# A change to a kernel

A Trainium2 kernel in raw Bass. Each change is traced through the code before it is run; then its result is given, and at the end why.

## The inputs

From the reference program:

~~~python
D_MODEL = 1024
BATCH = 1
SEQ = 256
DEPTH = 1
MIX_WIDTH = D_MODEL
CONV_WIDTH = MIX_WIDTH // 2
FFT_WIDTH = MIX_WIDTH - CONV_WIDTH
GROUP_DIM = 64
CONV_HEADS = CONV_WIDTH // GROUP_DIM
FFT_GROUPS = FFT_WIDTH // GROUP_DIM
IN_PROJ_WIDTH = 3 * CONV_WIDTH + FFT_WIDTH
CONV_K = 3
MEM_LEN = 256
XATTN_HEADS = 4
XATTN_HEAD_DIM = D_MODEL // XATTN_HEADS
N_EXPERTS = 32
TOP_K = 4
D_EXPERT = D_MODEL
SWIGLU_LIMIT = 7.0
SWIGLU_ALPHA = 1.702
ROW_BLOCK = 128
EPS = 1e-5
DEPTH_2 = 4
N_MIXERS = 3
ROPE_THETA = 500000.0
EPS_2 = 1e-6
Q_BLOCK = 128
MASK_VALUE = -1e30
A_HEADS = 8
A_HEAD_DIM = D_MODEL // A_HEADS // 2
A_V_DIM = 2 * A_HEAD_DIM
A_ROT = A_HEAD_DIM // 4
B_HEADS = 16
B_Q_RANK = 384
B_KV_RANK = 256
B_NOPE = 64
B_ROPE = 32
B_V = 64
C_GROUPS = ((128, 1), (512, 4), (2048, 16))
C_HEADS = 16
C_HEAD_DIM = 64
C_ROT = C_HEAD_DIM // 4
C_BLOCK = 64
FFN_DIM = -(-8 * D_MODEL // (3 * 256)) * 256
N_A = (DEPTH_2 + 2) // 3
N_B = (DEPTH_2 + 1) // 3
N_C = DEPTH_2 // 3
def setup_inputs(seed=0):
    out = dict(first_inputs(seed))
    for name, value in second_inputs(seed + 1).items():
        if name != "x":
            out[name + "_2"] = value
    return out
def setup_inputs(seed=0):
    import zlib
    import numpy as np
    out = dict(_drawn_inputs(seed))
    spreads = {}
    factors = {'norm_xattn': 8.0,
     'b_gate_up': 3.304,
     'b_down': 2.682,
     'final_norm_2': 2.829,
     'a_lambda_q2_2': 3.265,
     'a_subln_2': 3.262,
     'b_q_norm_2': 8.0,
     'b_kv_norm_2': 8.0}
    for name, (base, spread) in spreads.items():
        noise = np.random.default_rng([zlib.crc32(name.encode()), seed]).standard_normal(out[name].shape)
        drawn = base * np.exp(spread * noise) if base else spread * noise
        out[name] = jnp.asarray(drawn.astype(out[name].dtype))
    for name, factor in factors.items():
        out[name] = (out[name] * factor).astype(out[name].dtype)
    return out
~~~

## The kernel

This version passes the check below. Parts that the changes do not touch are left out, as marked.

~~~python
import math
import numpy as np
import concourse.bass as bass
from concourse import mybir
from contextlib import ExitStack
F32 = mybir.dt.float32
F32R = mybir.dt.float32r
I32 = mybir.dt.int32
ALU = mybir.AluOpType
ACT = mybir.ActivationFunctionType
AX = mybir.AxisListType
D = 1024
S = 256
P = 128
KB = D // P
NT = S // P
# ... lines 17 to 20 left out
TOP = 4
CAP = 64
LEVELS = S // CAP
ITEMS = E + 16
FB = 22
EPS1, EPS2 = 1e-5, 1e-6
LIMIT, ALPHA = 7.0, 1.702
R = 4
SR = 2
UW = 2048
# ... lines 31 to 94 left out
PRE = {"w_in": 0, "w_k": 8, "w_v": 12, "w_out": 16, "w_q": 20, "w_o": 24}
N_PRE = 28
# ... lines 97 to 102 stand in the diff
    for _n in _names:
        POST[_n, _l] = _at
# ... lines 105 to 107 left out
N_POST = _at
def program(nc, x, mem, consts, dft, params, pre, post, router, bgu, bdown, wgu, wdn, out):
    ctx = ExitStack()
    with ctx:
        def sb(name, shape, dt=F32):
            return ctx.enter_context(nc.sbuf_tensor(name, shape, dt))
        def sem(name):
            return ctx.enter_context(nc.semaphore(name))
# ... lines 116 to 119 left out
        hid_hi = sb("hid_hi", [P, 4, S], F32R)
        hid_lo = sb("hid_lo", [P, 4, S], F32R)
        w_hi = sb("w_hi", [P, SR, UW], F32R)
        w_lo = sb("w_lo", [P, SR, UW], F32R)
# ... lines 124 to 128 left out
        prob = sb("prob", [P, 2, 1536])
        probt = sb("probt", [P, 1536])
        sq = prob[:, :, :].rearrange("p a n -> p (a n)")[:, 0:KB * S].rearrange("p (k n) -> p k n", n=S)
        root = sb("root", [P, S])
        rstd = sb("rstd", [P, S])
        eps1 = sb("eps1", [P, 1])
        eps2 = sb("eps2", [P, 1])
# ... lines 136 to 141 left out
        bank = [ctx.enter_context(nc.psum_tensor(f"bank{b}", [P, 512], F32)) for b in range(8)]
        def c(name):
            a, n = CONST[name]
            return con[:, a:a + n]
        def g(name, k=0):
            return par[:, PARAM[name] + k:PARAM[name] + k + 1]
        def blocks(a, w=S):
            return a.rearrange("p (b n) -> p b n", n=w)
        def f32(a):
            return a.bitcast(F32)
        def area(at, n):
            return big[:, at * 256:(at + n) * 256]
        ones, ident = c("ones"), c("ident")
# ... lines 155 to 161 left out
        post_done, post_hi, post_lo = sem("post_unit_done"), sem("post_unit_rounded"), sem("post_unit_split")
        s_nhi, s_nlo = sem("norm_rounded"), sem("norm_split")
        s_osp = sem("att_out_rounded")
        s_evac = sem("tile_evacuated")
# ... lines 166 to 170 left out
        s_tab = sem("rope_table_scaled")
        s_link = sem("dve_step")
        s_raw, s_rot = sem("rope_raw"), sem("rope_rotated")
        s_fpq, s_fpe, s_fy = sem("fft_seq_done"), sem("fft_seq_copied"), sem("fft_group_done")
        s_sc, s_max, s_exp, s_prob, s_tr, s_pt, s_pv, s_o = (sem("att_" + n) for n in ("scores", "max", "exp", "prob", "turned", "probt", "pv", "out"))
# ... lines 176 to 185 left out
        POST_PH = Phase(post_in, post_hi, post_lo, post_done, N_POST)
# ... lines 187 to 191 left out
        def split_act(act, ph, u, i=0, per=0):
            if u >= ph.n:
                return
            w = ph.cols(u)
            act.wait_ge(ph.arrived[u % R], 16 * (u // R + 1) + i * (16 * per // R))
            if u >= SR:
                act.wait_ge(ph.done, u - SR + 1 + i * per)
            act.activation(w_hi[:, u % SR, 0:w], ring[:, u % R, 0:w], ACT.Copy).then_inc(ph.hi, 1)
        def split_dve(dve, ph, u, i=0, per=0):
            if u >= ph.n:
                return
            w = ph.cols(u)
            dve.wait_ge(ph.hi, u + 1 + i * per)
            dve.tensor_tensor(w_lo[:, u % SR, 0:w], ring[:, u % R, 0:w], f32(w_hi[:, u % SR, 0:w]), ALU.subtract).then_inc(ph.lo, 1)
        def wait_unit(pe, ph, u, i=0, per=0):
            pe.wait_ge(ph.lo, u + 1 + i * per)
        def products(pe, out, w, x, k0, k1, start, stop, **kw):
            for k in range(k0, k1):
                (wh, wl), (xh, xl) = w(k), x(k)
                pe.matmul(out, wh, xh, start=start and k == k0, stop=False, **kw)
                pe.matmul(out, wh, xl, start=False, stop=False, **kw)
                mm = pe.matmul(out, wl, xh, start=False, stop=stop and k == k1 - 1, **kw)
            return mm
# ... lines 215 to 274 left out
                dve.scalar_tensor_tensor(out[k], a, g(m["gain"][0], m["gain"][1] + k), rstd[:, :], ALU.mult, ALU.mult).then_inc(s_norm, 1)
# ... lines 276 to 278 left out
                    dve.tensor_tensor(m["lo"][k], out[k], f32(m["dst"][k]), ALU.subtract).then_inc(s_nlo, 1)
# ... lines 280 to 285 left out
        link = Link()
        JOBS = {}
        tiles_so_far = [0]
        def add_tiles(name, n):
            JOBS[name] = tiles_so_far[0]
            tiles_so_far[0] += n
            return JOBS[name]
        def tile_bank(t):
            return bank[4 + t % 4]
        def tile_free(pe, t, i=0, per=0):
            if t >= 4:
                pe.wait_ge(s_evac, t - 3 + i * per)
# ... lines 298 to 324 left out
        def project(pe, ph, u, t, kind, src, kc=KB, i=0, per=0, tper=None, between=None):
# ... lines 326 to 364 left out
            def reduce(self, dve):
                dve.wait_ge(s_hsq, 4 * self.j + 4)
                if self.j:
                    dve.wait_ge(s_hsum, self.j)
                dve.tensor_reduce(ssq[:, :], sq.rearrange("p k n -> p n k"), AX.X, ALU.add).then_inc(s_hss, 1)
# ... lines 370 to 379 left out
            def root(self, act):
                act.wait_ge(s_hsum, self.j + 1)
                if self.j:
                    act.wait_ge(s_hrstd, self.j)
                act.activation(hroot[:, :], bank[0][:, 0:S + 4], ACT.Sqrt, bias=self.eps[:, 0:1], scale=1.0 / D).then_inc(s_hroot, 1)
            def rstd(self, dve, tiles):
                dve.wait_ge(s_hroot, self.j + 1)
                if tiles:
                    dve.wait_ge(s_evac, tiles)
                dve.reciprocal(hrstd[:, :], hroot[:, :]).then_inc(s_hrstd, 1)
                dve.wait_ge(s_hrstd, self.j + 1)
        rows = hrstd[:, 0:S]
        rows2 = rows.unsqueeze(1).to_broadcast([P, 2, S])
        def column(t_):
            return hrstd[:, S + 2 * t_:S + 2 * t_ + 1]
        def hand_stage(h):
            def act_(act):
                for i in range(4):
                    h.hi(act, i)
                for i in range(4):
                    h.square(act, i)
            def dve_(dve):
                for i in range(4):
                    h.lo(dve, i)
            stage(act=act_, dve=dve_)
        def tile_done(eng, ph, u, i=0, per=0):
            eng.wait_ge(ph.done, u + 1 + i * per)
        his = [ht[:, k, :] for k in range(KB)]
        los = [hl[:, k, :] for k in range(KB)]
        hts = list(zip(his, los))
# ... lines 410 to 422 left out
        memt = blocks(area(40, 8))
        raw = probt[:, 0:1024].rearrange("p (a n) -> p a n", a=2)
# ... lines 425 to 433 stand in the diff
            STAGES.append(dict(pe=pe, act=act, dve=dve, sp=sp))
        def loads(ph, dram, u0, n, width=UW):
            def run(sp):
                for u in range(u0, u0 + n):
                    if u >= R:
                        sp.wait_ge(ph.lo, u - R + 1)
                    sp.dma_start(ring[:, u % R, 0:width], dram[u, :, 0:width]).then_inc(ph.arrived[u % R], 16)
            return run
        def splits_act(ph, u0, n):
            def run(act):
                for u in range(u0, u0 + n):
                    split_act(act, ph, u + SR)
# ... lines 446 to 452 stand in the diff
                for i in range(n):
                    if hand is not None and i == 0:
                        project_first(pe, ph, u0, t0, kinds[0], src, hand)
                    else:
                        project(pe, ph, u0 + i, t0 + i, kinds[i], src, kc, between=hand.total if hand is not None and i == 1 else None)
            def act_(act):
                for i in range(n):
                    split_act(act, ph, u0 + i + SR)
                    if hand is not None and i == 0:
                        hand.root(act)
            def dve_(dve):
                if hand is not None:
                    hand.reduce(dve)
                for i in range(n):
                    split_dve(dve, ph, u0 + i + SR)
                    if hand is not None and i == 0:
# ... lines 469 to 492 stand in the diff
            def act_(act):
                for i in range(4):
# ... lines 495 to 501 left out
            def dve_(dve):
# ... lines 503 to 527 left out
        att_count = dict(sc=0, mx=0, exp=0, prob=0, tr=0, pt=0, pv=0, o=0)
        def attention(name, heads, groups, twins, q, k, v, pv_parts, o_dst, scale, ready, masks=None, coef=None, o_free=None):
# ... lines 530 to 540 left out
            W = groups * S
# ... lines 542 to 563 left out
            def pr(h, w=0):
                return prob[:, h % 2, w * 512:w * 512 + NT * W].rearrange("p (t n) -> p t n", t=NT)
# ... lines 566 to 649 left out
            def turned(act, h):
                act.wait_ge(s_tr, base["tr"] + h + 1)
                if h >= 1:
                    act.wait_ge(s_pv, base["pv"] + h)
                for j in range(groups):
                    ins = act.activation(probt[:, j * 512:(j + 1) * 512], tbank(h, j)[:, :], ACT.Copy)
                ins.then_inc(s_pt, 1)
            def outs(dve, n):
# ... lines 658 to 665 left out
                if isinstance(o_dst(n), tuple):
                    hi, lo = o_dst(n)
# ... lines 668 to 673 left out
            def dve_(dve):
# ... lines 675 to 685 left out
            def act_(act):
                exps(act, 0)
                for h in range(heads):
                    if h + 1 < heads:
                        exps(act, h + 1)
                    turned(act, h)
            stage(pe=pe_, act=act_, dve=dve_)
            return base["o"] + (heads // 2 if pairs else heads)
        rope_count = [0]
# ... lines 695 to 701 stand in the diff
            R_ = rot
            tabs_ = tabs if hand is None else scaled
            cos2, sin2 = (tabs_[:, a * S:(a + 1) * S].unsqueeze(1).to_broadcast([P, 2, S]) for a in range(2))
            def index(l):
                return sum(1 for x_ in spec[:l] if x_[1])
            turned_at = [l for l in range(n) if spec[l][1]]
            def wait_two_before(eng, l, i):
                a = index(l)
                if a >= 2:
                    eng.wait_ge(s_evac, t0 + turned_at[a - 2] + 1 + i * n)
                elif r0 or times > 1 or t0:
                    eng.wait_ge(s_evac, t0 + i * n)
            def place(l, i):
# ... lines 715 to 739 left out
            def body_act(act, i):
                for l in range(n):
# ... lines 742 to 749 left out
                    act.activation(raw[:, r % 2, :], tile_bank(t0 + l)[:, :], ACT.Copy).then_inc(s_raw, 1)
            def body_dve(dve, i, base, dyn):
# ... lines 752 to 755 left out
                for l in range(n):
                    tb = tile_bank(t0 + l)
                    b2 = tb[:, :].rearrange("p (a n) -> p a n", a=2)
                    if not (first and l == 1):
                        split_dve(dve, ph, u0 + l + SR, i, n)
                    if first and l == 0:
                        split_dve(dve, ph, u0 + 1 + SR, i, n)
                        hand.rstd(dve, t0)
                        dve.tensor_tensor(blocks(scaled), blocks(tabs), rows2, ALU.mult).then_inc(s_tab, 1)
                        dve.wait_ge(s_tab, 1 + table_count[0])
                        table_count[0] += 1
                    if not spec[l][1]:
                        tile_done(dve, ph, u0 + l, i, n)
                        if hand is None:
                            dve.tensor_copy(place(l, i), b2).then_inc(s_evac, 1)
                        else:
                            dve.tensor_scalar(place(l, i)[:, 0, :], tb[:, 0:S], column(0), None, ALU.mult)
                            dve.tensor_scalar(place(l, i)[:, 1, :], tb[:, S:2 * S], column(1), None, ALU.mult).then_inc(s_evac, 1)
                        continue
                    r = r0 + index(l)
                    dve.wait_ge(s_raw, r + 1 + i * per_r)
                    dve.wait_ge(s_evac, t0 + l + i * n)
                    dve.tensor_tensor(m1, blocks(raw[:, r % 2, :]), cos2, ALU.mult)
                    dve.wait_ge(s_rot, r + 1 + i * per_r)
# ... lines 780 to 786 stand in the diff
                body_pe(pe, 0)
                if times > 1:
                    with pe.Fori(1, times) as i:
                        body_pe(pe, i)
            def act_(act):
                body_act(act, 0)
                if times > 1:
                    with act.Fori(1, times) as i:
                        body_act(act, i)
            def dve_(dve):
                base = link.n
                body_dve(dve, 0, base, 0)
                if times > 1:
                    with dve.Fori(1, times) as i:
                        body_dve(dve, i, base, i * per_r)
                link.n = base + per_r * times
            def sp_(sp):
                if times == 1:
                    return loads(ph, dram, u0, n, kc * 256)(sp)
                with sp.Fori(0, times) as i:
                    for l in range(n):
                        u = u0 + l
# ... lines 809 to 815 stand in the diff
        gup = area(10, 2).rearrange("p (b n) -> p b n", n=S)
        sr2 = area(12, 2).rearrange("p (b n) -> p b n", n=S)
# ... lines 818 to 824 stand in the diff
            out_hand = Hand(gain, eps, lambda eng, i: eng.wait_ge(s_evac, x0 + i + 1)) if gain else None
            def gu(q):
# ... lines 827 to 834 left out
            def out_unit(pe, j, i=0):
# ... lines 836 to 841 left out
                wh, wl = (w_[:, u % SR, :].rearrange("p (k n) -> p k n", k=2) for w_ in (w_hi, w_lo))
# ... lines 843 to 866 left out
            def pe_(pe):
                each(pe, step_pe)
                out_unit(pe, FB // 2 - 1)
# ... lines 870 to 895 left out
            def act_(act):
# ... lines 897 to 904 left out
            def scale_gate(dve, q, i):
# ... lines 906 to 908 left out
                tb = tile_bank(t0 + q)
# ... lines 910 to 912 left out
            def hidden(dve, q, i, base):
                k = base + q + i * TP
                dve.wait_ge(s_sig, g0 + q + 1 + i * TP)
                dve.tensor_tensor(sr2[:, q % 2, :], sgm[:, q % 2, :], rows, ALU.mult).then_inc(s_link, 1)
# ... lines 917 to 919 left out
                dve.tensor_tensor(full[:, q % 2, :], gup[:, q % 2, :], sr2[:, q % 2, :], ALU.mult).then_inc(s_full, 1)
            def split_hidden(dve, q, i, base):
# ... lines 922 to 928 stand in the diff
                    split_dve(dve, POST_PH, gu(0) + SR)
                    hand.rstd(dve, t0)
# ... lines 931 to 946 left out
            def dve_(dve):
# ... lines 948 to 987 left out
        stage(pe=lambda pe: pe.wait_ge(s_const, 48), act=first_act, dve=first_dve, sp=first_sp)
        lamw = sb("lamw", [P, 64])
        lam_e = sb("lam_e", [P, 8])
        lam_neg = sb("lam_neg", [P, 2])
        sub_g = sb("sub_g", [P, 2])
# ... lines 993 to 1011 left out
        stage(dve=lam_dve, act=lam_act)
        wait_x = lambda eng, k: eng.wait_ge(s_x, 16)
        def first_splits(ph, sp=None):
# ... lines 1015 to 1024 left out
        dests = [blocks(area(2 * i, 2)) for i in range(6)] + [u_tok[:, :, 0:256], u_tok[:, :, 256:512]]
# ... lines 1026 to 1058 left out
        stage(pe=fft_pe, act=fft_act, dve=conv_dve)
# ... lines 1060 to 1063 left out
        ys_ = rounded("mix", 0, 8)
# ... lines 1065 to 1068 left out
        o_n = attention("xattn", 4, 1, 1,
                        lambda h, j, t_: [qx[2 * h + a][:, t_ * P:(t_ + 1) * P] for a in range(2)],
                        lambda h, j: [kx[2 * h + a] for a in range(2)],
                        lambda h, ch, part: vx[:, ch, h * 256 + part * P:h * 256 + (part + 1) * P], "two",
                        lambda n: (ht[:, 2 * n:2 * n + 2, :], hl[:, 2 * n:2 * n + 2, :]), 256 ** -0.5, lambda pe: pe.wait_ge(s_evac, t_q))
# ... lines 1074 to 1095 left out
        def rt(k, w=64):
# ... lines 1097 to 1196 left out
            def turn(f, i):
                pe.wait_ge(m_gue, 4 * i + f + 3)
                pe.wait_ge(m_u, 4 * i + f + 1)
                for c_ in range(2):
                    mm = pe.transpose(bank[4 + f % 2][:, c_ * P:(c_ + 1) * P], gu_s[f % 2][:, c_ * P:(c_ + 1) * P], ident)
                mm.then_inc(m_th, 1)
# ... lines 1203 to 1282 left out
        def moe_dve(dve):
# ... lines 1284 to 1381 left out
            with dve.Fori(0, n) as i:
# ... lines 1383 to 1392 left out
                for b_ in range(4):
# ... lines 1394 to 1396 left out
                    dve.tensor_tensor(o, o, bank[(0, 1, 4, 5)[b_]][:, :].rearrange("p (a n) -> p a n", a=2), ALU.add).then_inc(m_add, 1)
            dve.wait_ge(m_add, 4 * n + 4)
            dve.memset(over[:, 60:61], 0.0).then_inc(s_big, 1)
        stage(pe=moe_pe, act=moe_act, dve=moe_dve, sp=moe_sp)
# ... lines 1401 to 1409 stand in the diff
                hand_stage(h_a)
# ... lines 1411 to 1454 stand in the diff
                s_kr, s_krd = sem("k_rope_rotated"), sem("k_rope_ready")
                def kr_pe(pe, t=t):
                    pe.wait_ge(s_evac, t)
                    pe.matmul(bank[1][:, 0:S], c("rot_b"), area(5, 1), start=True, stop=True).then_inc(s_kr, 1)
                def kr_dve(dve):
# ... lines 1460 to 1462 left out
                    dve.tensor_tensor(area(6, 1), area(14, 1), area(15, 1), ALU.add).then_inc(s_krd, 1)
# ... lines 1464 to 1467 left out
                spec = [("T", i >= 4, 16 + 2 * i, 0) for i in range(6)]
# ... lines 1469 to 1474 left out
                o_n = attention("b", 16, 1, 1,
# ... lines 1476 to 1480 left out
                h_f = resid_stage("b_o", POST_PH, post, POST["b_o", l], ob_, lambda pe, o_n=o_n: pe.wait_ge(s_o, o_n), *h_ffn)
# ... lines 1482 to 1499 left out
        stage(sp=last_sp)
# ... lines 1501 to 1523 left out
def lay_out(inputs):
# ... lines 1525 to 1531 left out
    def units(w, names=None):
        K, N = w.shape
        u = w.reshape(K // P, P, N // 256, 256).transpose(2, 1, 0, 3).reshape(N // 256, P, -1)
        out = np.zeros((u.shape[0], P, UW), np.float32)
        out[:, :, :u.shape[2]] = u
        return list(out)
# ... lines 1538 to 1541 left out
        return w.reshape(KB, P, 2, f // P, P).transpose(3, 1, 0, 2, 4).reshape(f // P, P, UW)
    def rows(w):
        return w.reshape(-1, 2, P, D).transpose(0, 2, 1, 3).reshape(-1, P, UW)
# ... lines 1545 to 1551 stand in the diff
            q = a["b_w_qb_2"][0].reshape(384, 16, 96)
            order = [4 * b + o for b in range(4) for o in (0, 2, 1, 3)]
            post += units(np.concatenate([q[:, :, :64].reshape(384, 1024), q[:, order, 64:].reshape(384, 512)], 1))
# ... lines 1555 to 1564 left out
    lam = np.concatenate([a[f"a_lambda_{n}_2"][l] for l in range(2) for n in ("q1", "k1", "q2", "k2")])
# ... lines 1566 to 1591 left out
~~~

## The check

Each version is built for the chip and then run in the instruction-level simulator with its race detector on. The run must end, and the outputs must be finite and agree with the reference within bounds. A version can fail by a data race, a semaphore race, a deadlock, NaN or inf, wrong values, a read of memory that it has not written, or a refusal by the build. The simulator fills memory that was never written with NaN and refuses most reads of bytes that still belong to an earlier tile. The race detector takes semaphore waits and drains, with what follows from them, as order. Queue order serves between TensorE's matmuls and transposes, except in the row-tile case below; on another engine it does not order a compute instruction's write after an earlier compute instruction's read, whatever the distance. It also counts as data races, when nothing orders them, two engines on one PSUM bank and 32-partition quadrant, reads included; two matmuls from different row tiles of one tiling mode into one bank and quadrant; and two Pool instructions in which different Q7 cores both read or both write the same 16 partitions, the cores being counted from each operand's start partition. A wait on an engine's compute instruction covers its earlier compute instructions. Most reads of SBUF or PSUM bytes last written under another tensor's name are refused, padding included.

## Change 1, to the kernel above

~~~diff
--- before.py
+++ after.py
@@ -97,6 +97,7 @@
 POST = {}
 _at = 0
 LAYER_UNITS = {"a_qkv": 12, "a_o": 4, "b_a": 3, "b_q": 6, "b_k": 4, "b_v": 4, "b_o": 4, "c_qkv": 36, "c_o": 4}
+A_ORDER = [0, 4, 8, 1, 5, 2, 6, 9, 3, 7, 10, 11]
 LAYERS = [["a_qkv", "a_o"], ["b_a", "b_q", "b_k", "b_v", "b_o"], ["c_qkv", "c_o"], ["a_qkv", "a_o"]]
 FFN_UNITS = FB + FB // 2
 for _l, _names in enumerate(LAYERS):
@@ -425,9 +426,9 @@
         flat = prob[:, :, :].rearrange("p a n -> p (a n)")
         scaled = flat[:, 0:512]
         m1, m2 = (blocks(flat[:, at:at + 512]) for at in (2048, 2560))
-        def rounded(name, hi, lo):
+        def rounded(name, hi, lo, pairs=True):
             a = [nc.alloc_sbuf_tensor_at(name + n, [P, KB, S], F32R, offset=big_at + at * S * 4) for n, at in (("_hi", hi), ("_lo", lo))]
-            return [(a[0][:, k, :], a[1][:, k, :]) for k in range(KB)]
+            return [(a[0][:, k, :], a[1][:, k, :]) for k in range(KB)] if pairs else a
         xadds = [0]
         STAGES = []
         def stage(pe=None, act=None, dve=None, sp=None):
@@ -446,7 +447,8 @@
             return run
         def copy_stage(name, ph, dram, u0, kinds, src, src_ready, dests, kc=KB, hand=None):
             n = len(kinds)
-            t0 = add_tiles(name, n)
+            pad = -n % 4
+            t0 = add_tiles(name, n + pad)
             def pe_(pe):
                 if hand is None:
                     src_ready(pe)
@@ -469,24 +471,27 @@
                         hand.rstd(dve, t0)
                     tile_done(dve, ph, u0 + i)
                     tb = tile_bank(t0 + i)
+                    inc = 1 + pad if i == n - 1 else 1
                     if scale[0] is None:
-                        dve.tensor_copy(dests[i], tb[:, :].rearrange("p (a n) -> p a n", a=2)).then_inc(s_evac, 1)
+                        dve.tensor_copy(dests[i], tb[:, :].rearrange("p (a n) -> p a n", a=2)).then_inc(s_evac, inc)
                     elif kinds[i] == "T":
-                        dve.tensor_tensor(dests[i], tb[:, :].rearrange("p (a n) -> p a n", a=2), rows2, ALU.mult).then_inc(s_evac, 1)
+                        dve.tensor_tensor(dests[i], tb[:, :].rearrange("p (a n) -> p a n", a=2), rows2, ALU.mult).then_inc(s_evac, inc)
                     else:
                         dve.tensor_scalar(dests[i][:, 0, :], tb[:, 0:S], column(0), None, ALU.mult)
-                        dve.tensor_scalar(dests[i][:, 1, :], tb[:, S:2 * S], column(1), None, ALU.mult).then_inc(s_evac, 1)
+                        dve.tensor_scalar(dests[i][:, 1, :], tb[:, S:2 * S], column(1), None, ALU.mult).then_inc(s_evac, inc)
             scale = [hand or (True if src_ready == "scaled" else None)]
             if src_ready == "scaled":
                 src_ready = none
             stage(pe=pe_, dve=dve_, act=act_, sp=loads(ph, dram, u0, n, kc * 256))
-            return t0 + n
-        def resid_stage(name, ph, dram, u0, src, src_ready, gain=None, eps=None):
+            return t0 + n + pad
+        def resid_stage(name, ph, dram, u0, src, src_ready, gain=None, eps=None, pe_body=None):
             t0 = add_tiles(name, 4)
             x0 = xadds[0]
             xadds[0] += 4
             hand = Hand(gain, eps, lambda eng, i: eng.wait_ge(s_evac, t0 + i + 1)) if gain else None
             def pe_(pe):
+                if pe_body is not None:
+                    return pe_body(pe, t0)
                 src_ready(pe)
                 for i in range(4):
                     project(pe, ph, u0 + i, t0 + i, "T", src)
@@ -695,7 +700,8 @@
         table_count = [0]
         def rope_stage(name, ph, dram, u0, spec, src, src_ready, rot, tabs, kc=KB, times=1, step=0, hand=None):
             n = len(spec)
-            t0 = add_tiles(name, n * times)
+            pad = -(n * times) % 4
+            t0 = add_tiles(name, n * times + pad)
             r0 = rope_count[0]
             per_r = sum(1 for x_ in spec if x_[1])
             rope_count[0] += per_r * times
@@ -780,7 +786,7 @@
                     dve.tensor_tensor(m2, blocks(bank[1 + r % 2][:, :]), sin2, ALU.mult).then_inc(s_link, 1)
                     k += 1
                     dve.wait_ge(s_link, base + k + dyn)
-                    dve.tensor_tensor(place(l, i), m1, m2, ALU.add).then_inc(s_evac, 1)
+                    dve.tensor_tensor(place(l, i), m1, m2, ALU.add).then_inc(s_evac, 1 + pad if l == n - 1 else 1)
             def pe_(pe):
                 if hand is None:
                     src_ready(pe)
@@ -809,7 +815,383 @@
                         sp.wait_ge(ph.lo, u - R + 1 + i * n)
                         sp.dma_start(ring[:, u % R, :], dram[bass.ds(i * n + u, 1), :, :].rearrange("a p n -> (a p) n")).then_inc(ph.arrived[u % R], 16)
             stage(pe=pe_, act=act_, dve=dve_, sp=sp_)
-            return t0 + n * times
+            return t0 + n * times + pad
+        sa = sb("diff_small", [P, 64])
+        s_sqr, s_stat, s_rt, s_rs, s_sca, s_ot, s_oh = (sem("diff_" + n) for n in ("squared", "stat", "root", "rstd", "scaled", "out_turned", "out_rounded"))
+        diff_pairs = [0]
+        def diff_stage(l, hand, lam, o_hi, o_lo):
+            U = POST["a_qkv", l]
+            t0 = add_tiles(("a_qkv", l), 12)
+            b0 = dict(att_count)
+            for key in ("sc", "mx", "exp", "prob", "tr", "pt", "pv"):
+                att_count[key] += 8
+            att_count["o"] += 4
+            p0 = diff_pairs[0]
+            diff_pairs[0] += 4
+            r0 = rope_count[0]
+            rope_count[0] += 8
+            tables0 = table_count[0]
+            table_count[0] += 1
+            scale = 64 ** -0.5
+            TURNED = {0: 0, 1: 1, 3: 2, 4: 3, 5: 4, 6: 5, 8: 6, 9: 7}
+            V_UNIT = (2, 7, 10, 11)
+            K_UNIT = (1, 4, 6, 9)
+            Q_PLACE = {0: 0, 1: 8, 3: 2, 4: 10, 5: 4, 6: 12, 8: 6, 9: 14}
+            va = area(16, 8).rearrange("p (t n) -> p t n", t=NT)
+            otok = area(36, 2).rearrange("p (a n) -> p a n", n=P)
+            junk = area(56, 8).rearrange("p (a n) -> p a n", n=P)
+            def pr(h, w=0):
+                return area(24 + 4 * (h % 2) + 2 * w, 2).rearrange("p (t n) -> p t n", t=NT)
+            def pt(h):
+                return area(32 + 2 * (h % 2), 2)
+            def ubank(n):
+                return bank[4 + n % 3]
+            def c_max(h, w):
+                return 4 * (h % 2) + 2 * w
+            def c_s0(h):
+                return 8 + h % 4 * 2
+            def c_s1(h):
+                return 16 + 2 * (h % 2)
+            def c_ssq(h):
+                return 32 + h % 4 * 2
+            C_R1, C_C, C_V, C_RT, C_RS = 20, 24, 28, 40, 44
+            def half(pe, n, h):
+                u = U + n
+                if h == 0:
+                    wait_unit(pe, POST_PH, u)
+                    if n >= 3:
+                        pe.wait_ge(s_evac, t0 + n - 2)
+                    else:
+                        tile_free(pe, t0 + n)
+                wh, wl = (w_[:, u % SR, :].rearrange("p (k n) -> p k n", k=KB) for w_ in (w_hi, w_lo))
+                o = ubank(n)[:, h * S:(h + 1) * S]
+                if n in V_UNIT:
+                    mm = products(pe, o, lambda k: (hts[k][0][:, h * P:(h + 1) * P], hts[k][1][:, h * P:(h + 1) * P]), lambda k: (wh[:, k, :], wl[:, k, :]), 0, KB, True, True)
+                else:
+                    mm = products(pe, o, lambda k: (wh[:, k, h * P:(h + 1) * P], wl[:, k, h * P:(h + 1) * P]), lambda k: hts[k], 0, KB, True, True)
+                if h:
+                    mm.then_inc(post_done, 1)
+            def rot(pe, n):
+                r = r0 + TURNED[n]
+                pe.wait_ge(s_raw, r + 1)
+                if TURNED[n]:
+                    before = [m for m in TURNED if TURNED[m] == TURNED[n] - 1][0]
+                    pe.wait_ge(s_evac, t0 + before + 1)
+                pe.matmul(bank[7][:, :], c("rot_ac"), raw[:, r % 2, :], start=True, stop=True).then_inc(s_rot, 1)
+            def scores(pe, h):
+                pe.wait_ge(s_evac, t0 + K_UNIT[h // 2] + 1)
+                if h:
+                    pe.wait_ge(s_exp, b0["exp"] + h)
+                for t in range(NT):
+                    for w in range(2):
+                        mm = pe.matmul(bank[w][:, t * S:(t + 1) * S], area(h, 1)[64 * w:64 * w + 64, t * P:(t + 1) * P], area(8 + h, 1)[64 * w:64 * w + 64, :], start=True, stop=True)
+                mm.then_inc(s_sc, 1)
+            def turn(pe, h):
+                pe.wait_ge(s_prob, b0["prob"] + h + 1)
+                if h:
+                    pe.wait_ge(s_pt, b0["pt"] + h)
+                for ch in range(2):
+                    for t in range(NT):
+                        mm = pe.transpose(bank[2][:, ch * S + t * P:ch * S + (t + 1) * P], pr(h)[:, t, ch * P:(ch + 1) * P], ident)
+                mm.then_inc(s_tr, 1)
+            def times_v(pe, h):
+                pe.wait_ge(s_pt, b0["pt"] + h + 1)
+                pe.wait_ge(s_evac, t0 + V_UNIT[h // 2] + 1)
+                if h % 2 == 0 and h:
+                    pe.wait_ge(s_o, b0["o"] + h // 2)
+                for t in range(NT):
+                    o = bank[3][:, (h % 2) * S + t * P:(h % 2) * S + (t + 1) * P]
+                    for ch in range(2):
+                        mm = pe.matmul(o, pt(h)[:, ch * S + t * P:ch * S + (t + 1) * P], va[:, ch, h * P:(h + 1) * P], start=(ch == 0), stop=(ch == 1))
+                mm.then_inc(s_pv, 1)
+            def turn_out(pe, p):
+                pe.wait_ge(s_sca, p0 + p + 1)
+                for a in range(4):
+                    mm = pe.transpose(bank[3][:, a * P:(a + 1) * P], otok[:, a, :], ident)
+                mm.then_inc(s_ot, 1)
+            def pe_(pe):
+                project_first(pe, POST_PH, U, t0, "T", hts, hand)
+                half(pe, 1, 0)
+                hand.total(pe)
+                half(pe, 1, 1)
+                rot(pe, 0)
+                half(pe, 2, 0)
+                half(pe, 2, 1)
+                rot(pe, 1)
+                half(pe, 3, 0)
+                half(pe, 3, 1)
+                scores(pe, 0)
+                half(pe, 4, 0)
+                rot(pe, 3)
+                half(pe, 4, 1)
+                scores(pe, 1)
+                half(pe, 5, 0)
+                rot(pe, 4)
+                turn(pe, 0)
+                half(pe, 5, 1)
+                times_v(pe, 0)
+                scores(pe, 2)
+                half(pe, 6, 0)
+                rot(pe, 5)
+                turn(pe, 1)
+                half(pe, 6, 1)
+                times_v(pe, 1)
+                scores(pe, 3)
+                half(pe, 7, 0)
+                rot(pe, 6)
+                turn(pe, 2)
+                half(pe, 7, 1)
+                turn_out(pe, 0)
+                scores(pe, 4)
+                half(pe, 8, 0)
+                times_v(pe, 2)
+                turn(pe, 3)
+                half(pe, 8, 1)
+                times_v(pe, 3)
+                scores(pe, 5)
+                half(pe, 9, 0)
+                rot(pe, 8)
+                turn(pe, 4)
+                half(pe, 9, 1)
+                turn_out(pe, 1)
+                turn(pe, 5)
+                half(pe, 10, 0)
+                rot(pe, 9)
+                half(pe, 10, 1)
+                scores(pe, 6)
+                half(pe, 11, 0)
+                times_v(pe, 4)
+                times_v(pe, 5)
+                half(pe, 11, 1)
+                turn(pe, 6)
+                scores(pe, 7)
+            def raw_copy(act, n):
+                r = r0 + TURNED[n]
+                tile_done(act, POST_PH, U + n)
+                if TURNED[n] >= 2:
+                    before = [m for m in TURNED if TURNED[m] == TURNED[n] - 2][0]
+                    act.wait_ge(s_evac, t0 + before + 1)
+                else:
+                    act.wait_ge(s_evac, t0)
+                act.activation(raw[:, r % 2, :], ubank(n)[:, :], ACT.Copy).then_inc(s_raw, 1)
+            def exps(act, h):
+                act.wait_ge(s_max, b0["mx"] + h + 1)
+                if h >= 2:
+                    act.wait_ge(s_tr, b0["tr"] + h - 1)
+                for w in range(2):
+                    for t in range(NT):
+                        m = c_max(h, w) + t
+                        s_ = (c_s1(h) if w else c_s0(h)) + t
+                        ins = act.activation(pr(h, w)[:, t, :], bank[w][:, t * S:(t + 1) * S], ACT.Exp, bias=sa[:, m:m + 1], scale=scale, accum_out=sa[:, s_:s_ + 1])
+                ins.then_inc(s_exp, 1)
+            def turned(act, h):
+                act.wait_ge(s_tr, b0["tr"] + h + 1)
+                if h >= 2:
+                    act.wait_ge(s_pv, b0["pv"] + h - 1)
+                act.activation(pt(h), bank[2][:, :], ACT.Copy).then_inc(s_pt, 1)
+            def squares(act, h):
+                act.wait_ge(s_pv, b0["pv"] + h // 2 * 2 + 2)
+                for t in range(NT):
+                    s_ = c_ssq(h) + t
+                    ins = act.activation(junk[:, 2 * h + t, :], bank[3][:, (h % 2) * S + t * P:(h % 2) * S + (t + 1) * P], ACT.Square, accum_out=sa[:, s_:s_ + 1])
+                ins.then_inc(s_sqr, 1)
+            def roots(act, p):
+                act.wait_ge(s_stat, p0 + p + 1)
+                act.activation(sa[:, C_RT:C_RT + 4], sa[:, C_V:C_V + 4], ACT.Sqrt).then_inc(s_rt, 1)
+            def out_hi(act, p):
+                act.wait_ge(s_ot, p0 + p + 1)
+                act.activation(o_hi[:, 2 * p:2 * p + 2, :], blocks(bank[3][:, :]), ACT.Copy, scale=sub_g[:, lam:lam + 1]).then_inc(s_oh, 1)
+            def act_(act):
+                split_act(act, POST_PH, U + 2)
+                raw_copy(act, 0)
+                split_act(act, POST_PH, U + 3)
+                hand.root(act)
+                raw_copy(act, 1)
+                split_act(act, POST_PH, U + 4)
+                raw_copy(act, 3)
+                split_act(act, POST_PH, U + 5)
+                exps(act, 0)
+                raw_copy(act, 4)
+                split_act(act, POST_PH, U + 6)
+                exps(act, 1)
+                turned(act, 0)
+                raw_copy(act, 5)
+                split_act(act, POST_PH, U + 7)
+                exps(act, 2)
+                turned(act, 1)
+                raw_copy(act, 6)
+                split_act(act, POST_PH, U + 8)
+                squares(act, 0)
+                squares(act, 1)
+                exps(act, 3)
+                turned(act, 2)
+                roots(act, 0)
+                split_act(act, POST_PH, U + 9)
+                exps(act, 4)
+                out_hi(act, 0)
+                turned(act, 3)
+                raw_copy(act, 8)
+                split_act(act, POST_PH, U + 10)
+                exps(act, 5)
+                squares(act, 2)
+                squares(act, 3)
+                turned(act, 4)
+                roots(act, 1)
+                raw_copy(act, 9)
+                split_act(act, POST_PH, U + 11)
+                out_hi(act, 1)
+                turned(act, 5)
+                split_act(act, POST_PH, U + 12)
+                exps(act, 6)
+                squares(act, 4)
+                squares(act, 5)
+                split_act(act, POST_PH, U + 13)
+                turned(act, 6)
+                exps(act, 7)
+                roots(act, 2)
+                out_hi(act, 2)
+                turned(act, 7)
+                squares(act, 6)
+                squares(act, 7)
+                roots(act, 3)
+                out_hi(act, 3)
+            cos2, sin2 = (scaled[:, a * S:(a + 1) * S].unsqueeze(1).to_broadcast([P, 2, S]) for a in range(2))
+            def rope(dve, n):
+                r = r0 + TURNED[n]
+                dve.wait_ge(s_raw, r + 1)
+                dve.wait_ge(s_evac, t0 + n)
+                dve.tensor_tensor(m1, blocks(raw[:, r % 2, :]), cos2, ALU.mult)
+                dve.wait_ge(s_rot, r + 1)
+                link(dve.tensor_tensor(m2, blocks(bank[7][:, :]), sin2, ALU.mult), dve)
+                dve.tensor_tensor(blocks(area(Q_PLACE[n], 2)), m1, m2, ALU.add).then_inc(s_evac, 1)
+            def values(dve, p):
+                n = V_UNIT[p]
+                tile_done(dve, POST_PH, U + n)
+                dve.tensor_scalar(va[:, 0, p * S:(p + 1) * S], ubank(n)[:, 0:S], column(0), None, ALU.mult)
+                dve.tensor_scalar(va[:, 1, p * S:(p + 1) * S], ubank(n)[:, S:2 * S], column(1), None, ALU.mult).then_inc(s_evac, 1)
+            def maxes(dve, h):
+                dve.wait_ge(s_sc, b0["sc"] + h + 1)
+                for w in range(2):
+                    m = c_max(h, w)
+                    ins = dve.tensor_reduce(sa[:, m:m + 2], blocks(bank[w][:, :]), AX.X, ALU.max)
+                link(ins, dve)
+                m = c_max(h, 0)
+                dve.tensor_scalar(sa[:, m:m + 4], sa[:, m:m + 4], -scale, None, ALU.mult).then_inc(s_max, 1)
+            def combine(dve, h):
+                dve.wait_ge(s_exp, b0["exp"] + h + 1)
+                r, c_ = C_R1 + 2 * (h % 2), C_C + 2 * (h % 2)
+                link(dve.reciprocal(sa[:, r:r + 2], sa[:, c_s1(h):c_s1(h) + 2]), dve)
+                link(dve.scalar_tensor_tensor(sa[:, c_:c_ + 2], sa[:, c_s0(h):c_s0(h) + 2], lam_neg[:, lam:lam + 1], sa[:, r:r + 2], ALU.mult, ALU.mult), dve)
+                for t in range(NT):
+                    ins = dve.scalar_tensor_tensor(pr(h)[:, t, :], pr(h, 1)[:, t, :], sa[:, c_ + t:c_ + t + 1], pr(h)[:, t, :], ALU.mult, ALU.add)
+                ins.then_inc(s_prob, 1)
+            def stats(dve, p):
+                a, q = c_s0(2 * p), c_ssq(2 * p)
+                dve.wait_ge(s_sqr, 2 * (p0 + p) + 2)
+                if p0 + p:
+                    dve.wait_ge(s_rt, p0 + p)
+                link(dve.scalar_tensor_tensor(sa[:, C_V:C_V + 4], sa[:, a:a + 4], EPS2, sa[:, a:a + 4], ALU.mult, ALU.mult), dve)
+                dve.scalar_tensor_tensor(sa[:, C_V:C_V + 4], sa[:, q:q + 4], 1.0 / P, sa[:, C_V:C_V + 4], ALU.mult, ALU.add).then_inc(s_stat, 1)
+            def out_scale(dve, p):
+                dve.wait_ge(s_rt, p0 + p + 1)
+                dve.reciprocal(sa[:, C_RS:C_RS + 4], sa[:, C_RT:C_RT + 4]).then_inc(s_rs, 1)
+                dve.wait_ge(s_rs, p0 + p + 1)
+                if p0 + p:
+                    dve.wait_ge(s_ot, p0 + p)
+                for a in range(4):
+                    ins = dve.tensor_scalar(otok[:, a, :], bank[3][:, a * P:(a + 1) * P], sa[:, C_RS + a:C_RS + a + 1], None, ALU.mult)
+                ins.then_inc(s_sca, 1)
+            def out_lo(dve, p):
+                dve.wait_ge(s_oh, p0 + p + 1)
+                dve.scalar_tensor_tensor(o_lo[:, 2 * p:2 * p + 2, :], blocks(bank[3][:, :]), sub_g[:, lam:lam + 1], f32(o_hi[:, 2 * p:2 * p + 2, :]), ALU.mult, ALU.subtract).then_inc(s_o, 1)
+            def dve_(dve):
+                hand.reduce(dve)
+                split_dve(dve, POST_PH, U + 2)
+                split_dve(dve, POST_PH, U + 3)
+                hand.rstd(dve, t0)
+                dve.tensor_tensor(blocks(scaled), blocks(c("cs_ac")), rows2, ALU.mult).then_inc(s_tab, 1)
+                dve.wait_ge(s_tab, tables0 + 1)
+                rope(dve, 0)
+                rope(dve, 1)
+                values(dve, 0)
+                split_dve(dve, POST_PH, U + 4)
+                maxes(dve, 0)
+                split_dve(dve, POST_PH, U + 5)
+                rope(dve, 3)
+                combine(dve, 0)
+                maxes(dve, 1)
+                split_dve(dve, POST_PH, U + 6)
+                rope(dve, 4)
+                combine(dve, 1)
+                maxes(dve, 2)
+                split_dve(dve, POST_PH, U + 7)
+                rope(dve, 5)
+                combine(dve, 2)
+                maxes(dve, 3)
+                split_dve(dve, POST_PH, U + 8)
+                stats(dve, 0)
+                rope(dve, 6)
+                combine(dve, 3)
+                out_scale(dve, 0)
+                values(dve, 1)
+                maxes(dve, 4)
+                split_dve(dve, POST_PH, U + 9)
+                out_lo(dve, 0)
+                combine(dve, 4)
+                maxes(dve, 5)
+                split_dve(dve, POST_PH, U + 10)
+                stats(dve, 1)
+                rope(dve, 8)
+                combine(dve, 5)
+                out_scale(dve, 1)
+                split_dve(dve, POST_PH, U + 11)
+                out_lo(dve, 1)
+                rope(dve, 9)
+                values(dve, 2)
+                maxes(dve, 6)
+                split_dve(dve, POST_PH, U + 12)
+                combine(dve, 6)
+                stats(dve, 2)
+                values(dve, 3)
+                maxes(dve, 7)
+                out_scale(dve, 2)
+                split_dve(dve, POST_PH, U + 13)
+                combine(dve, 7)
+                out_lo(dve, 2)
+                stats(dve, 3)
+                out_scale(dve, 3)
+                out_lo(dve, 3)
+            stage(pe=pe_, act=act_, dve=dve_, sp=loads(POST_PH, post, U, 12))
+            def blocks_of(pe, u, o, k0, k1):
+                wh, wl = (w_[:, u % SR, :].rearrange("p (k n) -> p k n", k=KB) for w_ in (w_hi, w_lo))
+                for k in range(k0, k1):
+                    for h in range(2):
+                        mm = products(pe, o[:, h * S:(h + 1) * S], lambda k_: (wh[:, k_, h * P:(h + 1) * P], wl[:, k_, h * P:(h + 1) * P]),
+                                      lambda k_: (o_hi[:, k_, :], o_lo[:, k_, :]), k, k + 1, k == 0 and h == 0, k == KB - 1, skip_group_check=True)
+                if k1 == KB:
+                    mm.then_inc(post_done, 1)
+            def out_body(pe, x0):
+                u = U + 12
+                pe.wait_ge(s_evac, t0 + 12)
+                wait_unit(pe, POST_PH, u)
+                pe.wait_ge(s_o, b0["o"] + 2)
+                blocks_of(pe, u, tile_bank(x0), 0, 4)
+                turn_out(pe, 2)
+                turn(pe, 7)
+                wait_unit(pe, POST_PH, u + 1)
+                blocks_of(pe, u + 1, tile_bank(x0 + 1), 0, 2)
+                times_v(pe, 6)
+                times_v(pe, 7)
+                blocks_of(pe, u, tile_bank(x0), 4, 6)
+                blocks_of(pe, u + 1, tile_bank(x0 + 1), 2, 6)
+                turn_out(pe, 3)
+                pe.wait_ge(s_o, b0["o"] + 4)
+                blocks_of(pe, u, tile_bank(x0), 6, 8)
+                blocks_of(pe, u + 1, tile_bank(x0 + 1), 6, 8)
+                o_pairs = [(o_hi[:, k, :], o_lo[:, k, :]) for k in range(KB)]
+                for i in (2, 3):
+                    project(pe, POST_PH, u + i, x0 + i, "T", o_pairs)
+            return out_body
         sgm = area(4, 2).rearrange("p (b n) -> p b n", n=S)
         gsc = area(6, 2).rearrange("p (b n) -> p b n", n=S)
         full = area(8, 2).rearrange("p (b n) -> p b n", n=S)
@@ -818,7 +1200,7 @@
         sig_count = [0]
         def ffn_stage(l, hand, gain, eps):
             u0 = POST["ffn", l]
-            t0 = add_tiles(("ffn", l), FB)
+            t0 = add_tiles(("ffn", l), FB + 2)
             g0 = sig_count[0]
             sig_count[0] += FB
             x0 = add_tiles(("ffn_x", l), 4)
@@ -922,7 +1304,7 @@
                 dve.wait_ge(s_hid, g0 + q + 1 + i * TP)
                 if q >= 4:
                     dve.wait_ge(post_done, ou(q // 2 - 2) + 1 + i * UP)
-                dve.tensor_tensor(hid_lo[:, q % 4, :], full[:, q % 2, :], f32(hid_hi[:, q % 4, :]), ALU.subtract).then_inc(s_evac, 1)
+                dve.tensor_tensor(hid_lo[:, q % 4, :], full[:, q % 2, :], f32(hid_hi[:, q % 4, :]), ALU.subtract).then_inc(s_evac, 3 if q == FB - 1 else 1)
             def step_dve(dve, j, i, base):
                 if j == 0:
                     hand.reduce(dve)
@@ -1401,9 +1783,7 @@
         moe_stage = lambda eng, k: eng.wait_ge(s_big, 1)
         first_splits(POST_PH)
         n_fin = norm_stage("first_final", xts, xts, ("norm_final", 0), D, eps1, moe_stage, none)
-        oa_, ob_, oc_ = rounded("a_out", 40, 48), rounded("b_out", 44, 52), ys_
-        sl = dict(sq=sem("subln_squared"), sm=sem("subln_summed"), rt=sem("subln_root"), rd=sem("subln_ready"), nm=sem("subln_scaled"), hi=sem("subln_rounded"))
-        sl_n = [0]
+        oa_, ob_, oc_ = rounded("a_out", 40, 48, False), rounded("b_out", 44, 52), ys_
         for l in range(4):
             if l == 0:
                 h_a = Hand(("attn", 0), eps2, lambda eng, i: norm_ready(eng, n_fin, 2 * i + 1))
@@ -1411,44 +1791,8 @@
             h_ffn = (("ffn", 8 * l), eps2)
             if l in (0, 3):
                 lam = 0 if l == 0 else 1
-                spec = [("T", True, 2 * i) for i in range(8)] + [("N", False, (16, i)) for i in range(4)]
-                t = rope_stage(f"a_qkv{l}", POST_PH, post, POST["a_qkv", l], [(*x_, 0) for x_ in spec], hts, none, c("rot_ac"), c("cs_ac"), hand=h_a)
-                va = area(16, 8).rearrange("p (t n) -> p t n", t=NT)
-                oa = [area(24 + h, 1) for h in range(8)]
-                o_n = attention(f"a{l}", 8, 1, 2,
-                                lambda h, j, t_: [area(h, 1)[64 * j:64 * j + 64, t_ * P:(t_ + 1) * P]],
-                                lambda h, j: [area(8 + h, 1)[64 * j:64 * j + 64, :]],
-                                lambda h, ch, part: va[:, ch, h * P:(h + 1) * P], "one",
-                                lambda n: oa[n], 64 ** -0.5, lambda pe, t=t: pe.wait_ge(s_evac, t), coef=lam_neg[:, lam:lam + 1])
-                def sub_act(act, k=sl_n[0], o_n=o_n):
-                    for h in range(8):
-                        act.wait_ge(s_o, o_n - 8 + h + 1)
-                        act.activation(sq[:, h, :], oa[h], ACT.Square).then_inc(sl["sq"], 1)
-                    for b in range(4):
-                        act.wait_ge(sl["sm"], 4 * k + b + 1)
-                        act.activation(area(32 + 2 * b, 2), bank[b][:, :], ACT.Sqrt, bias=eps2[:, 0:1], scale=1.0 / P).then_inc(sl["rt"], 1)
-                    for h in range(8):
-                        act.wait_ge(sl["nm"], 8 * k + h + 1)
-                        act.activation(oa_[h][0], oa[h], ACT.Copy).then_inc(sl["hi"], 1)
-                def sub_pe(pe, k=sl_n[0], o_n=o_n):
-                    pe.wait_ge(s_o, o_n)
-                    for h in range(8):
-                        pe.wait_ge(sl["sq"], 8 * k + h + 1)
-                        mm = pe.matmul(bank[h // 2][:, (h % 2) * S:(h % 2 + 1) * S], ones, sq[:, h, :], start=True, stop=True)
-                        if h % 2:
-                            mm.then_inc(sl["sm"], 1)
-                def sub_dve(dve, k=sl_n[0], lam=lam):
-                    for b in range(4):
-                        dve.wait_ge(sl["rt"], 4 * k + b + 1)
-                        link(dve.reciprocal(area(32 + 2 * b, 2), area(32 + 2 * b, 2)), dve)
-                        for h in (2 * b, 2 * b + 1):
-                            dve.scalar_tensor_tensor(oa[h], oa[h], sub_g[:, lam:lam + 1], area(32 + h, 1), ALU.mult, ALU.mult).then_inc(sl["nm"], 1)
-                    for h in range(8):
-                        dve.wait_ge(sl["hi"], 8 * k + h + 1)
-                        dve.tensor_tensor(oa_[h][1], oa[h], f32(oa_[h][0]), ALU.subtract).then_inc(sl["rd"], 1)
-                sl_n[0] += 1
-                stage(act=sub_act, pe=sub_pe, dve=sub_dve)
-                h_f = resid_stage(f"a_o{l}", POST_PH, post, POST["a_o", l], oa_, lambda pe, n=sl_n[0]: pe.wait_ge(sl["rd"], 8 * n), *h_ffn)
+                out_body = diff_stage(l, h_a, lam, *oa_)
+                h_f = resid_stage(f"a_o{l}", POST_PH, post, POST["a_o", l], None, None, *h_ffn, pe_body=out_body)
             elif l == 1:
                 t = copy_stage("b_a", POST_PH, post, POST["b_a", l], "TTT", hts, none, [blocks(area(2 * i, 2)) for i in range(3)], hand=h_a)
                 lat = lambda eng, k, t=t: eng.wait_ge(s_evac, t)
@@ -1545,7 +1889,8 @@
     post = []
     for l in range(4):
         if l in (0, 3):
-            post += units(a["a_w_qkv_2"][l // 3]) + units(a["a_w_o_2"][l // 3])
+            qkv = units(a["a_w_qkv_2"][l // 3])
+            post += [qkv[n] for n in A_ORDER] + units(a["a_w_o_2"][l // 3])
         elif l == 1:
             w = a["b_w_a_2"][0]
             post += units(np.concatenate([w[:, :640], w[:, 640:], w[:, 640:], w[:, 640:], w[:, 640:]], 1))
~~~

### Trace

1. Hunks in order:
 - `A_ORDER` permutes the 12 qkv units.
 - `rounded(..., pairs)` can return whole tensors.
 - `copy_stage` and `rope_stage` pad tile counts to 4, and the last `s_evac` increment carries the pad.
 - `resid_stage` takes `pe_body`.
 - `diff_stage` is new: areas 0–63, banks 0–7, `sa`, seven semaphores.
 - FFN tiles become FB+2, with last increment 3.
 - Layers 0 and 3 call `diff_stage`; the sub-layer norm block goes.
 - `lay_out` reorders units.

2. Unit order. Position 0 is Q0, 1 K0, 2 V0, 3 Q1, 4 K1, 5 Q2, 6 K2, 7 V1, 8 Q3, 9 K3, 10 V2, 11 V3. `Q_PLACE` gives 0→0, 1→8, 3→2, 4→10, 5→4, 6→12, 8→6, 9→14, with `V_UNIT = (2, 7, 10, 11)`, `K_UNIT = (1, 4, 6, 9)`. All agree, and each Q precedes its K.

3. Padding. `b_a`: n=3, pad 1. `b_q`: n=6, pad 2; its last entry is turned (`i >= 4`), so it reaches the padded increment. Could the pad repeat inside `Fori`? `c_qkv` has 36 units in all, so n*times = 36 gives pad 0. FFN: 22 + 2 with increment 3 on q = 21. The call that passes q = 21 is in left-out lines; the PE peels its last unit literally (`out_unit(pe, FB // 2 - 1)`), which fits a literal q, but the DVE line is unseen. Visible counts (8, 4, 12, 36, 24 and the fours) are multiples of 4, so `tile_bank(t0)` is bank 4 and agrees with `ubank(0)`.

4. Projection banks 4–6. `half(n)` for n≥3 waits `s_evac >= t0+n-2`, meaning tile n-3, the last user of bank 4+n%3, is evacuated. For n=1,2 `tile_free` waits for counts t0-2 and t0-1, which cover the earlier tiles in banks 5 and 6. Evacuations on DVE run 0,1,2,3,4,5,6,7,8,9,10,11. Two start groups share a bank, but the first half is complete before the second clears bits. Closed.

5. Bank 7 and `raw`. `rot(0)` waits `s_raw`, whose copy waited `s_evac >= t0`, covering the previous stage's bank 7. Later `rot`s wait the preceding rope. Raw slot r%2 is overwritten only after the rope two before. `m1` is rewritten after `s_evac >= t0+n`. Closed.

6. Banks 0, 1. `scores(h)` waits `s_exp` for h-1, and those exps waited the maxes. The first scores wait `s_evac >= t0+2`, behind `hand.rstd`, behind the root that reads bank 0. The row tiles w=0 and w=1 go to separate banks, as the Trainium skill's PSUM page requires.

7. Banks 2, 3. `turn(h)` waits `s_pt` h. `times_v(2p)` waits out_lo(p-1); squares wait both heads of the pair; `out_scale` waits `s_sqr`; `turn_out` waits `s_sca`; `out_hi` waits `s_ot`; `out_lo` waits `s_oh`. The chain has no two engines together on bank 3.

8. `sa`. exps(4) rewrites columns 8,9 that stats(0) reads: exps(4) waits maxes(4), after stats(0) in DVE code, and a wait on an engine's compute instruction covers its earlier compute instructions. exps(6) against stats(1): stats(1) precedes maxes(6). `c_s1` columns: maxes(2) follows combine(0). squares(4) waits `s_pv` 6; times_v(4) waited out_lo(1), after stats(0). `C_V` is held by `s_rt`, `C_RT` by stats(p) coming after out_scale(p-1), `C_R1` and `C_C` by links. Every column read is written first: maxes fill four, exps four, squares two per head.

9. Areas. Q 0–7, K 8–15, V 16–23, `pr` 24–31, `pt` 32–35, `otok` 36–37, a_out 40–55, `junk` 56–63 with index up to 15. No overlaps. exps(h≥2) wait turn(h-2), which follows combine; turned(h≥2) wait `s_pv` h-1; `otok` waits `s_ot`. a_out bytes are written and read under their own names. The declared size of `big` is left out.

10. Deadlock, first trip. rot(0) needs raw_copy(0), after split U+2, which needs tile 0 done. half(2) needs DVE split U+2, after hand.reduce. rot(1) needs rope(0), behind hand.rstd; ACT's root waits hand.total, issued in unit 1. scores(0) needs rope(1). half(4,0) needs split U+4, after values(0), which needs tile 2. All issued earlier.

11. Middle. turn_out(0) needs out_scale(0): DVE passes split U+8 (tile 6), stats(0) (times_v 0 and 1), rope(6) (rot 6 issued), combine(3) (exps 3). Roots(0) follows turned(2), whose turn(2) was issued before half(7,1). times_v(2) needs values(1), tile 7 done, and out_lo(0): behind maxes(4) (scores 4 issued), split U+9 (tile 7), and out_hi(0), behind exps(4). turn_out(1) needs split U+10 (tile 8), squares 2,3 (times_v 3 issued), rope(8), combine(5), roots(1) after turned(4) (turn 4 issued). Closed.

12. Last. scores(6) needs rope(9), after out_lo(1), after turn_out(1): issued. times_v(4) needs values(2), tile 10: done. turn(6) needs combine(6), after split U+12 (tile 10). In `out_body`, `s_evac >= t0+12` needs stats(2) (times_v 5 issued) and values(3). turn_out(2) needs maxes(7) and roots(2) after turned(6), exps(7): issued. times_v(6) needs out_lo(2): turn_out(2) issued. The tail drains in order.

13. Residual accumulation. `blocks_of` starts only at k=0, h=0; the skill's PSUM page says that clears the whole bank's bits, so h=1 overwrites first and then adds. Pairs 4–5 are read after times_v(6) waited out_lo(2); 6–7 after `s_o` +4. Units finish u, then u+1.

14. Arithmetic. Weights become e0 + (-λ·s0/s1)·e1, i.e. the output times s0. The variance is ssq/128 + EPS2·s0², so dividing by its root removes s0. Column order (head, t) matches bank 3 and `otok`; `sub_g` is applied per value feature after the turn.

15. Forecast. No fault is met in printed lines. The riskiest new access is bank 3's reuse between pairs, closed by `pe.wait_ge(s_o, b0["o"] + h // 2)`. Residual doubt is the unseen FFN call with q = 21 and the size of `big`. A pass is expected.

Verdict before the run: it passes the check (chance of passing: 85 in 100).

### Result

The version deadlocked.

~~~text
DeadlockException: Deadlock detected!
simulate(): machine quiescent with 6 timeline(s) still parked — deadlock:
  Core 0: DVE waits for an instruction of its own.
  The program has branches, so an instruction said to be still to come may never run.
  Core 0: DVE is stuck at I-16616 (EventSemaphore, just before kernel.py:784): rope_table_scaled (Sem152) is 2 and must be >= 3. DVE I-17655 (TensorTensor, kernel.py:1112) would add 1, but comes 566 instructions after this wait, on the same engine.
  Core 0: ACT is stuck at I-13618 (Activation, kernel.py:756): tile_evacuated (Sem134) is 124 and must be >= 125. DVE I-16621 (TensorTensor, kernel.py:789) would add 1, but comes 3 instructions after I-16616, where DVE is stuck; 79 more instructions would add to it.
  Core 0: PL is stuck at I-18278 (EventSemaphore): barrier_Pool_Activation_PE_DVE_SP_gather (Sem96) is 0 and must be >= 4. DVE I-18273 (Drain, just after kernel.py:276) would add 1, but comes 915 instructions after I-16616, where DVE is stuck; 3 more instructions would add to it.
  Core 0: SP is stuck at I-18332 (FusedRegOps, just before kernel.py:816): post_unit_split (Sem130) is 107 and must be >= 108. DVE I-16630 (TensorTensor, kernel.py:206) would add 1, but comes 8 instructions after I-16616, where DVE is stuck; 81 more instructions would add to it.
  Core 0: PE is stuck at I-7241 (EventSemaphore, just before kernel.py:735): rope_raw (Sem154) is 12 and must be >= 13. ACT I-13618 (Activation, kernel.py:756) would add 1, but ACT is stuck at it; 21 more instructions would add to it.
~~~

## Trying a fix

DVE waits for `rope_table_scaled` at 3 while it is 2, and the next increment lies later on DVE itself. `rope_raw` 12 against 13 and `tile_evacuated` 124 against 125 place this in layer 2's `c_qkv`: layer 0 turned eight tiles, `b_q` two and this stage two. Two scalings have run, layer 0's and this stage's own. Yet `diff_stage` reads and raises `table_count` while stages are defined, so layers 0 and 3 take 0 and 1 and leave 2. `rope_stage` reads it only when its body is emitted, so it waits for 1 + 2. Layer 3's `tables0 + 1` is 2, one too low for the third scaling. The change's early `table_count[0] += 1` set this off. Both stages must count at one time; counting at emission in `diff_stage` mends both waits and leaves the passing rope code alone.

~~~diff
--- before.py
+++ after.py
@@ -831,6 +831,4 @@
             r0 = rope_count[0]
             rope_count[0] += 8
-            tables0 = table_count[0]
-            table_count[0] += 1
             scale = 64 ** -0.5
             TURNED = {0: 0, 1: 1, 3: 2, 4: 3, 5: 4, 6: 5, 8: 6, 9: 7}
@@ -1111,5 +1109,6 @@
                 hand.rstd(dve, t0)
                 dve.tensor_tensor(blocks(scaled), blocks(c("cs_ac")), rows2, ALU.mult).then_inc(s_tab, 1)
-                dve.wait_ge(s_tab, tables0 + 1)
+                dve.wait_ge(s_tab, 1 + table_count[0])
+                table_count[0] += 1
                 rope(dve, 0)
                 rope(dve, 1)
~~~

DVE emission now gives waits for 1, 2 and 3 in layers 0, 2 and 3, each matched by the increment just before it. The other new counters are all taken at definition by every user. The `tile_evacuated` total of 124 is a multiple of four and fits the padding through two FFNs. The remaining risk is a race or wrong value in layer 3's second use of `diff_stage`, or in values never compared before; the wait order printed there looks closed. Chance of passing: 84 in 100.

The patched version passed the check.

The pass confirms that the program no longer stops at the scaling waits and that the outputs agree; the patched version was not run on a chip. It does not show by itself that layer 3's wait had been too low. The try rests in part on left-out lines: the calls of `rope_stage` for `b_q` and `c_qkv`, which decide whether `hand` is given, and the lines in which `attention` reads and raises `att_count`. The patch cures the fault, adds no order beyond the right counts and gives up no part of the change. `rope_stage` could instead take its number while stages are built, when `hand` is given.

## Why change 1 failed

The deciding rule comes from the code's arithmetic: a Python counter that numbers semaphore waits must be read and raised in the order in which the increments are issued. `stage` only appends closures to `STAGES`, so code in a stage's body and code in its closures run at different times.

Before the change, every scaled rope read and raised the counter inside `body_dve`, at emission and in order, which kept each wait equal to its own increment.

A chip would hang too: the Trainium skill's page on debugging hangs lists unsatisfiable semaphore waits among the causes.

The trace in hindsight. No step visited `s_tab` or `table_count`. Step 1 left them out of the `diff_stage` line. Step 3 examined `rope_stage` for its pad only, and steps 10 to 12 traced deadlocks inside `diff_stage` alone. Step 15's "No fault is met in printed lines" is therefore false: the wait `dve.wait_ge(s_tab, 1 + table_count[0])` in `rope_stage` and the early `table_count[0] += 1` in `diff_stage` are both printed.

Listing the waits for layers 0, 2 and 3 beside the semaphore shows it: 1, 3 and 2 against values of 1, 2 and 3. The patched version makes them equal.

Step 15 named bank 3's reuse as the riskiest access and the unseen FFN call as a doubt; the message points to neither. Step 7 is loose in one link: `out_scale` waits `s_rt`, and the wait on `s_sqr` stands in `stats`, which comes before it on DVE, so the order that step 7 claims still holds.

To carry over. When a new stage shares a Python counter with an existing deferred stage, check whether each reads and raises it at build time or at emission, then list every wait value beside the semaphore's value in emission order.
